# A change to a kernel

A Trainium2 kernel in raw Bass. Each change is traced through the code before it is run; then its result is given, and at the end why.

## The inputs

From the reference program:

~~~python
D_MODEL = 1024
BATCH = 1
SEQ = 256
DEPTH = 1
PLE_DIM = 256
D_FF = 2816
MLA_HEADS = 8
MLA_NOPE = 64
MLA_ROPE = 32
MLA_QK = MLA_NOPE + MLA_ROPE
MLA_V = 64
MLA_Q_RANK = 256
MLA_KV_RANK = 128
ROPE_THETA = 10000.0
DIFF_HEADS = 4
DIFF_QK = 64
DIFF_V = 2 * DIFF_QK
MIX_WIDTH = MLA_HEADS * MLA_V + DIFF_HEADS * DIFF_V
IN_SIZES = (MLA_Q_RANK, MLA_KV_RANK, MLA_ROPE,
            DIFF_HEADS * 2 * DIFF_QK, DIFF_HEADS * 2 * DIFF_QK, DIFF_HEADS * DIFF_V)
N_IN = sum(IN_SIZES)
IN_OFFSETS = [int(v) for v in np.cumsum(IN_SIZES)[:-1]]
Q_BLOCK = 128
EPS = 1e-6
DEPTH_2 = 2
N_EVEN = (DEPTH_2 + 1) // 2
N_ODD = DEPTH_2 // 2
HG_HEADS = 4
HG_DK = 128
HG_DV = 128
HG_WIDTH = HG_HEADS * HG_DK
HG_CHUNK = 32
CV_CH = D_MODEL - HG_HEADS * HG_DV
CV_K = 31
IN_COLS = 4 * HG_WIDTH + 2 * CV_CH
POOL_WINDOWS = (2, 4, 8, 16)
POOL_GROUPS = len(POOL_WINDOWS)
POOL_CH = D_MODEL // POOL_GROUPS
MEM_LEN = 256
XA_HEADS = 4
XA_DH = D_MODEL // XA_HEADS
LN_EPS = 1e-5
RMS_EPS = 1e-6
def setup_inputs(seed=0):
    out = dict(first_inputs(seed))
    for name, value in second_inputs(seed + 1).items():
        if name != "x":
            out[name + "_2"] = value
    return out
def setup_inputs(seed=0):
    import zlib
    import numpy as np
    out = dict(_drawn_inputs(seed))
    spreads = {}
    factors = {'g_ffn1': 5.415,
     'g_mix': 3.133,
     'g_q_lat': 8.0,
     'g_kv_lat': 8.0,
     'g_mla_q': 8.0,
     'g_mla_k': 8.0,
     'g_diff_q': 6.005,
     'g_diff_k': 6.309,
     'g_diff_sub': 5.774,
     'g_ffn2': 7.943,
     'g_ple_in': 8.0,
     'b_ple_gate': 8.0,
     'g_ple_out': 6.263,
     'lb_param_2': 6.795,
     'mem_ln_g_2': 8.0,
     'mem_ln_b_2': 5.492,
     'hg_norm_g_2': 8.0,
     'cv_b_2': 64.0,
     'cv_ln_g_2': 64.0,
     'cv_ln_b_2': 64.0,
     'pool_scale_2': 8.0}
    for name, (base, spread) in spreads.items():
        noise = np.random.default_rng([zlib.crc32(name.encode()), seed]).standard_normal(out[name].shape)
        drawn = base * np.exp(spread * noise) if base else spread * noise
        out[name] = __import__('jax').numpy.asarray(drawn.astype(out[name].dtype))
    for name, factor in factors.items():
        out[name] = (out[name] * factor).astype(out[name].dtype)
    return out
~~~

## The kernel

This version passes the check below. Parts that the changes do not touch are left out, as marked.

~~~python
import math
from contextlib import ExitStack
import numpy as np
import concourse.bass as bass
from concourse import mybir
F32 = mybir.dt.float32
F32R = mybir.dt.float32r
I32 = mybir.dt.int32
ALU = mybir.AluOpType
ACT = mybir.ActivationFunctionType
AX_X = mybir.AxisListType.X
P = 128
S = 256
D = 1024
DC = D // P
D_FF = 2816
FJ = D_FF // P
Q_RANK, KV_RANK = 256, 128
MLA_HEADS, NOPE, ROPE, MLA_V = 8, 64, 32, 64
DIFF_HEADS, DIFF_QK, DIFF_V = 4, 64, 128
HG_HEADS, HG_CHUNK = 4, 32
NCHUNK = S // HG_CHUNK
CV_CH, CV_K = 512, 31
CC = CV_CH // P
POOL_WINDOWS = (2, 4, 8, 16)
XA_HEADS = 4
ALPHA = 4 ** 0.25
LN_EPS, RMS_EPS = 1e-5, 1e-6
LAMBDA_INIT = 0.8 - 0.6 * math.exp(0.0)
SCALE_MLA = (NOPE + ROPE) ** -0.5
SCALE_DIFF = DIFF_QK ** -0.5
SCALE_XA = (D // XA_HEADS) ** -0.5
BIG = 3e38
MAGIC = float(0x5F3759DF)
TILES = 8
BLK = TILES * P
RAW = 6
RING = 3
FFN_BLOCKS = 3 * FJ
WARM = 22
LAYOUT = [("ffn1", FFN_BLOCKS), ("w_in", 16), ("mem0a", 2), ("kup", 1), ("vup", 1), ("mem0b", 1), ("qup", 2), ("mem0c", 13),
# ... lines 42 to 45 left out
FIRST = {}
COUNT = dict(LAYOUT)
NB = 0
# ... lines 49 to 51 left out
PRM = {}
NPRM = 0
# ... lines 54 to 59 left out
CST = {}
NCST = 0
# ... lines 62 to 68 left out
    def put(name, a):
        c[:a.shape[0], CST[name]:CST[name] + a.shape[1]] = a
# ... lines 71 to 102 left out
def build(nc, xT, memT, pT, prm_d, cst_d, w_d, out):
    with ExitStack() as ctx:
        def sb(name, shape, dt=F32):
            return ctx.enter_context(nc.sbuf_tensor(name, shape, dt))
        def sem(name):
            return ctx.enter_context(nc.semaphore(name))
        PB = [ctx.enter_context(nc.psum_tensor(f"bank{i}", [P, 512], F32)) for i in range(8)]
# ... lines 110 to 113 left out
        SX = S + 2
# ... lines 115 to 125 left out
        rstd = sb("rstd", [P, S])
        mu = sb("mu", [P, S])
        rlat = sb("rlat", [P, 512])
        rv = sb("rv", [P, 512])
        stat_sum = rv[:, :]
        rt = sb("rt", [P, 512])
        rows = sb("rows", [32, 512])
        small = sb("small", [P, 192])
        ARENA = 12544
# ... lines 135 to 146 left out
        wsum = [small[:, 184 + 4 * k:188 + 4 * k] for k in range(2)]
        def col(name, k=0, n=1, rows=P):
            return prm[0:rows, PRM[name] + k:PRM[name] + k + n]
        def const(name, a, n, rows=P):
            return cst[0:rows, CST[name] + a:CST[name] + a + n]
        ident = const("ident", 0, P)
        causal = const("causal", 0, P)
        def rows_of(name, h, rows=P):
            return const(name, 30 - 2 * h, 32, rows)
        def spread(h, n=P):
            return const("spread", h * P, n, 32)
        def region(at, *shape):
            n = 1
            for k in shape:
                n *= k
            v = arena[:, at:at + n]
            assert at + n <= ARENA
            if len(shape) == 2:
                v = v.rearrange("p (a b) -> p a b", b=shape[1])
            if len(shape) == 3:
                v = v.rearrange("p (a b c) -> p a b c", b=shape[1], c=shape[2])
            return v, at + n
# ... lines 169 to 190 left out
        UB = S + CV_K - 1
        NG = HG_HEADS * NCHUNK
        ub, at = region(0, CC, UB)
        conv, at = region(at, CC, S)
        ag, at = region(at, CC, S)
        s0 = at
        logf, at = region(at, HG_HEADS, S)
        eb, _ = region(s0, HG_HEADS, S)
        sc, _ = region(s0, 2, 512)
        s1 = at
        bsum, at = region(at, HG_HEADS, S)
        go_on, at = region(at, HG_HEADS, S)
        ho_sq_buf, _ = region(s1, HG_HEADS, S)
        s2 = at
        hk, at = region(at, HG_HEADS, S)
        hq, at = region(at, HG_HEADS, S)
        hv, at = region(at, 2, 512)
        s3 = at
        kt, at = region(at, HG_HEADS, S)
        kend_t, _ = region(s3, 2, 512)
        sig_g, at = region(at, HG_HEADS, S)
        hg, at = region(at, HG_HEADS, S)
        ho = ag
        conv_sig_buf = hq
        state = [xs[:, 4 * k:4 * k + 4, 1, :].rearrange("p c (n v) -> p c n v", v=P) for k in range(2)]
        def state_of(h, n):
            return state[h % 2][:, n // 2, n % 2, :]
        xq = q_mla
        WPAD = max(POOL_WINDOWS)
        win = []
        at = 0
        for _ in range(8):
            buf, at = region(at, 2, WPAD + S)
            win.append(buf)
        pool_p, at = region(at, DC, S)
        def sems(names):
            return [sem(n) for n in names.split()]
        x_in = [sem(f"x_in{k}") for k in range(2)]
# ... lines 229 to 249 left out
        e_plus, e_last, e_minus, e_end, qt_ready, kend_dif, kt_ready, kend = sems(
            "e_plus e_last e_minus e_end qt_ready kend_dif kt_ready kend")
        sc_ps, sc_ready, kend_ps, kend_tr, ds_ps, st_ready, ho_ps, ho_sq, ho_stat, ho_rows, ho_bc = sems(
            "sc_ps sc_ready kend_ps kend_tr ds_ps st_ready ho_ps ho_sq ho_stat ho_rows ho_bc")
        g_sig, g_silu, hy_f, hy_hi, hy_lo = sems("g_sig g_silu hy_f hy_hi hy_lo")
        conv_done, conv_sq, conv_stat, conv_t, conv_ln, cy_f, cy_hi, cy_lo = sems(
            "conv_done conv_sq conv_stat conv_t conv_ln cy_f cy_hi cy_lo")
        xq_evac, xo_hi, xo_lo, ln_ready, gb_hi, gb_lo, pool_chain, xn_pool, pool_ready, pool_hi, pool_lo = sems(
            "xq_evac xo_hi xo_lo ln_ready gb_hi gb_lo pool_chain xn_pool pool_ready pool_hi pool_lo")
        RES = {v: 8 * (v - 1) for v in range(1, 11)}
        NORMED = [0, 1, 2, 3, 5, 6, 7, 8, 9, 10]
        SQ = {v: 8 * k for k, v in enumerate(NORMED)}
        STAT = {v: k + 1 for k, v in enumerate(NORMED)}
        FILL = {v: 8 * k for k, v in enumerate([0, 1, 2, 3, 4, 5, 6, 8, 9])}
        SUM = {v: 6 * k for k, v in enumerate([2, 5, 6, 9])}
        LNQ = {v: k for k, v in enumerate([5, 6, 8, 9])}
        TR = {5: 0, 8: 8, 10: 16}
        XN = {5: 0, 7: 8, 8: 16, 10: 24}
        LN_COL = {5: 0, 6: 16, 7: 32, 8: 8, 9: 24, 10: 40}
        STAT_BANK = {0: 0, 1: 6, 2: 0, 3: 6, 5: 0, 6: 0, 7: 4, 8: 0, 9: 0, 10: 6}
        FREE = {1: FIRST["w_in"], "mix": FIRST["mem0a"], 2: FIRST["ffn2"], 3: FIRST["ple_proj"], 4: FIRST["mem1a"],
                "hy": FIRST["mem1b"], 5: FIRST["xa_q0"], "xo0": FIRST["xa_o0"], 6: FIRST["ffn3"], "pool": FIRST["mem1c"],
                8: FIRST["xa_q1"], "xo1": FIRST["xa_o1"], 9: FIRST["ffn4"]}
        POOL_BLOCKS = [(FIRST["w_in"], FIRST["ffn2"] + RING), (FIRST["ple_proj"], FIRST["ffn3"] + RING),
                       (FIRST["mem1c"], FIRST["ffn4"] + RING)]
        def pool_made(b):
            return sum(min(max(b - first, 0), end - first) for first, end in POOL_BLOCKS)
        def by_pool(b):
            return any(first <= b < end for first, end in POOL_BLOCKS)
        HEADS = [("diff", h, 0) for h in range(DIFF_HEADS)] + [("mla", h, 0) for h in range(MLA_HEADS)]
        NH = len(HEADS)
        XA = [[("xa", h, l) for h in range(XA_HEADS)] for l in range(2)]
        KV_FILL = (0, 1, 2, 3, 4, 8, 11)
        KV_FREE = 16 - len(KV_FILL)
        UP_BANK = (4, 5, 2, 3)
        PP_BANK = (4, 5, 7, 0)
        XQ_BANK = (6, 7, 4, 5, 6, 7, 6, 7)
        BC_BANK = (0, 1, 4, 5)
        def half(bank, k):
            return PB[bank][:, (k % 2) * S:(k % 2) * S + S]
        def bc(ap, n):
            return ap.rearrange("p (o s) -> p o s", o=1).broadcast_to([ap.shape[0], n, ap.shape[1]])
        def out_bank(n):
            return 4 + (n + 2) % 4
        def flat(ap):
            return ap.rearrange("p a b -> p (a b)")
# ... lines 296 to 318 left out
        def _(pool):
            def part_lo(b, i=0):
                pool.wait_ge(hi_ready, b + 1 + RAW * i)
                nc.gpsimd.tensor_tensor(w_lo[:, b % RING, :], w_raw[:, b % RAW, :], w_hi[:, b % RING, :].bitcast(F32),
                                        ALU.subtract).then_inc(lo_pool, 1)
            def normed(v):
# ... lines 325 to 327 left out
                for c in range(0, DC, 2):
                    w = xs[:, c:c + 2, 0, :]
                    nc.gpsimd.tensor_tensor(w, w, bc(rstd[:], 2), ALU.mult).then_inc(pool_chain, 1)
                    pool.wait_ge(pool_chain, 8 * k + c + 1)
                    nc.gpsimd.tensor_tensor(w, w, bc(mu[:], 2), ALU.add).then_inc(pool_chain, 1)
                    pool.wait_ge(pool_chain, 8 * k + c + 2)
                    for j in (c, c + 1):
# ... lines 335 to 351 left out
        def _(act):
            act.dma_start(prm[:], prm_d).then_inc(prm_in, 16)
            nb = [0]
            def part_hi(b, i=0):
                act.wait_ge(raw_in[b % RAW], 16 * (b // RAW + 1) + 16 * i)
                if b >= RING:
                    act.wait_ge(block_done, b - RING + 1 + RAW * i)
                nc.scalar.activation(w_hi[:, b % RING, :], w_raw[:, b % RAW, :], ACT.Copy).then_inc(hi_ready, 1)
            def behind(b, i=0):
                if b + RING < NB:
                    part_hi(b + RING, i)
            def blk():
                behind(nb[0])
                nb[0] += 1
                return nb[0] - 1
            def done(b, i=0):
                act.wait_ge(block_done, b + 1 + RAW * i)
            def square(v, c):
                act.wait_ge(res_ready, RES[v] + c + 1)
                nc.scalar.activation(xs[:, c, 1, :], xs[:, c, 0, :], ACT.Square).then_inc(sq_ready, 1)
            def rms_hi(v, g, c):
                if c == 0 and v:
                    act.wait_ge(block_done, FREE[v])
                nc.scalar.activation(x_hi[:, c, :], xs[:, c, 0, :], ACT.Copy, scale=col(g, c)).then_inc(xh_ready, 1)
            def ln_gain(v, c):
                act.wait_ge(t_ready, TR[v] + c + 1)
                at = LN_COL[v] + c
                g, h = (col("ln_g", at), col("ln_b", at)) if v == 10 else (ln_ga[:, at:at + 1], ln_ba[:, at:at + 1])
                nc.scalar.activation(xs[:, c, 0, :], xs[:, c, 0, :], ACT.Identity, scale=g, bias=h).then_inc(xn_ready, 1)
            def ln_hi(v):
                act.wait_ge(block_done, FREE[v])
                for k, name in enumerate(("ln_g", "ln_b")):
                    nc.scalar.activation(xw_hi[:, :, S + k:S + k + 1], col(name, LN_COL[v], DC).rearrange("p (c o) -> p c o", o=1),
                                         ACT.Copy).then_inc(gb_hi, 1)
                for c in range(DC):
                    nc.scalar.activation(x_hi[:, c, :], xs[:, c, 0, :], ACT.Copy, scale=col("ln_g", LN_COL[v] + c)).then_inc(xh_ready, 1)
            def ffn(f, b0):
                def sig(j, b, par, i=0):
                    act.wait_ge(ffn_z, FJ * f + j + 1 + 2 * i)
                    nc.scalar.activation(sig_buf[:, par, :], z_buf[:, par, :], ACT.Sigmoid).then_inc(ffn_sig, 1)
                def hidden_hi(j, par, i=0):
                    act.wait_ge(ffn_h, FJ * f + j + 1 + 2 * i)
                    nc.scalar.activation(h_hi[:, par, :], u_buf[:, par, :], ACT.Copy).then_inc(ffn_hh, 1)
                def step(j, b, par, i=0):
                    behind(b, i)
                    behind(b + 1, i)
                    sig(j, b + 1, par, i)
                    behind(b + 2, i)
                    hidden_hi(j, par, i)
# ... lines 401 to 409 left out
            def mem_blocks(l, lo, hi):
                for m in range(lo, hi):
                    b = blk()
                    if m < DC:
                        done(b)
                        nc.scalar.activation(k_mem[l][:, m, :], half(6 + m % 2, 0), ACT.Copy).then_inc(mem_evac, 1)
                    elif m % 2:
                        c = (m - DC) // 2
                        done(b)
                        nc.scalar.activation(v_mem[l][:, :, c * S:(c + 1) * S],
                                             PB[6 + c % 2][:, :].rearrange("p (t n) -> p t n", n=S),
                                             ACT.Copy).then_inc(mem_evac, 1)
# ... lines 422 to 435 left out
            def turned(n):
                act.wait_ge(t_ps, n + 1)
                nc.scalar.activation(flat(pt_buf[:, n % 2, :, :]), PB[2 + n % 2][:, :], ACT.Copy).then_inc(t_copy, 1)
# ... lines 439 to 617 left out
            for t in range(2):
                act.wait_ge(kend_ps, t + 1)
                nc.scalar.activation(kend_t[:, t, :], PB[2 + t][:, :], ACT.Copy).then_inc(kend_tr, 1)
            def gate_sigmoid(h):
                done(blk())
                nc.scalar.activation(sig_g[:, h, :], half(6 + h % 2, h // 2), ACT.Sigmoid).then_inc(g_sig, 1)
            gate_sigmoid(0)
            for h in range(HG_HEADS):
                if h < HG_HEADS - 1:
                    gate_sigmoid(h + 1)
                else:
                    mem_blocks(1, 2, 3)
                act.wait_ge(ho_ps, h + 1)
                nc.scalar.activation(ho[:, h, :], half(4 + h % 2, 0), ACT.Copy)
                nc.scalar.activation(ho_sq_buf[:, h, :], half(4 + h % 2, 0), ACT.Square).then_inc(ho_sq, 1)
            mem_blocks(1, 3, 4)
            for c in range(CC):
                act.wait_ge(conv_done, c + 1)
                nc.scalar.activation(xs[:, c, 1, :], conv[:, c, :], ACT.Square).then_inc(conv_sq, 1)
            mem_blocks(1, 4, 5)
            mem_blocks(1, 5, 6)
            for c in range(CC):
                act.wait_ge(conv_t, c + 1)
                nc.scalar.activation(conv_sig_buf[:, c, :], conv[:, c, :], ACT.Sigmoid, scale=col("cv_g", c), bias=col("cv_lnb", c))
                nc.scalar.activation(conv[:, c, :], conv[:, c, :], ACT.Identity, scale=col("cv_g", c),
                                     bias=col("cv_lnb", c)).then_inc(conv_ln, 1)
            act.wait_ge(block_done, FREE["hy"])
            for h in range(HG_HEADS):
                act.wait_ge(hy_f, h + 1)
                nc.scalar.activation(x_hi[:, h, :], ho[:, h, :], ACT.Copy).then_inc(hy_hi, 1)
            for c in range(CC):
                act.wait_ge(cy_f, c + 1)
                nc.scalar.activation(x_hi[:, 4 + c, :], conv[:, c, :], ACT.Copy).then_inc(cy_hi, 1)
            mem_blocks(1, 6, 7)
            for c in range(DC):
# ... lines 653 to 681 left out
        def _(dve):
            nb = [0]
            chain = [0]
            def link(ins):
                ins.then_inc(vec_chain, 1)
                chain[0] += 1
                dve.wait_ge(vec_chain, chain[0])
            def mark(ins):
                ins.then_inc(vec_chain, 1)
                chain[0] += 1
            def settle():
                dve.wait_ge(vec_chain, chain[0])
            def part_lo(b, i=0):
                if by_pool(b):
                    return
                dve.wait_ge(hi_ready, b + 1 + RAW * i)
                nc.vector.tensor_tensor(w_lo[:, b % RING, :], w_raw[:, b % RAW, :], w_hi[:, b % RING, :].bitcast(F32),
                                        ALU.subtract).then_inc(lo_ready, 1)
            def behind(b, i=0):
                if b + RING < NB:
                    part_lo(b + RING, i)
            def blk():
                behind(nb[0])
                nb[0] += 1
                return nb[0] - 1
            def done(b, i=0):
                dve.wait_ge(block_done, b + 1 + RAW * i)
            def low(dst, src, hi, signal):
                nc.vector.tensor_tensor(dst, src, hi.bitcast(F32), ALU.subtract).then_inc(signal, 1)
            def low_gain(dst, src, g, hi, signal):
                nc.vector.scalar_tensor_tensor(dst, src, g, hi.bitcast(F32), ALU.mult, ALU.subtract).then_inc(signal, 1)
            def rsqrt(y, v):
                rsqrt_guess(y, v)
                return rsqrt_steps(y, v, 3)
            def rsqrt_guess(y, v):
                t = rt[0:y.shape[0], 0:y.shape[1]]
                link(nc.vector.tensor_scalar(t.bitcast(I32), v.bitcast(I32), 1, None, ALU.logical_shift_right))
                link(nc.vector.tensor_scalar(y.bitcast(I32), t.bitcast(I32), -1.0, MAGIC, ALU.mult, ALU.add))
            def rsqrt_steps(y, v, steps):
                t = rt[0:y.shape[0], 0:y.shape[1]]
                for k in range(steps):
                    link(nc.vector.tensor_tensor(t, y, y, ALU.mult))
                    link(nc.vector.scalar_tensor_tensor(t, t, -0.5, v, ALU.mult, ALU.mult))
                    last = nc.vector.scalar_tensor_tensor(y, t, 1.5, y, ALU.add, ALU.mult)
                    if k < steps - 1:
                        link(last)
                return last
            def norm_rows(src, n):
                link(nc.vector.tensor_scalar(rv[0:32, 0:S], src, 1.0 / n, RMS_EPS, ALU.mult, ALU.add))
                return rsqrt(rows[:, 0:S], rv[0:32, 0:S])
            def rms_stat(v):
                dve.wait_ge(stat_ready, STAT[v])
                link(nc.vector.tensor_scalar(rv[:, 0:S], PB[STAT_BANK[v]][:, 0:S], 1.0 / D, RMS_EPS, ALU.mult, ALU.add))
                rsqrt(rstd[:], rv[:, 0:S]).then_inc(rstd_ready, 1)
                dve.wait_ge(rstd_ready, v + 1)
            def rms_lo(v, g, lo=0, hi=DC):
                for c in range(lo, hi):
                    dve.wait_ge(xh_ready, FILL[v] + c + 1)
                    low_gain(x_lo[:, c, :], xs[:, c, 0, :], col(g, c), x_hi[:, c, :], xl_ready)
            def ln_stat(bank, n, r, m):
                link(nc.vector.tensor_scalar(m, PB[bank][:, 0:S], 1.0 / n, None, ALU.mult))
                link(nc.vector.tensor_tensor(rt[:, 0:S], m, m, ALU.mult))
                link(nc.vector.scalar_tensor_tensor(rv[:, 0:S], PB[bank][:, S:2 * S], 1.0 / n, rt[:, 0:S], ALU.mult,
                                                    ALU.subtract))
                link(nc.vector.tensor_scalar(rv[:, 0:S], rv[:, 0:S], 0.0, LN_EPS, ALU.max, ALU.add))
                link(rsqrt(r, rv[:, 0:S]))
                return nc.vector.scalar_tensor_tensor(m, m, -1.0, r, ALU.mult, ALU.mult)
            def centre(view, c, r, m, signal):
                w = view[:, c:c + 2, :]
                link(nc.vector.tensor_tensor(w, w, bc(r, 2), ALU.mult))
                for k in range(2):
                    nc.vector.tensor_tensor(view[:, c + k, :], view[:, c + k, :], m, ALU.add).then_inc(signal, 1)
            def ln_operand(v):
                for k, name in enumerate(("ln_g", "ln_b")):
                    dve.wait_ge(gb_hi, 2 * LNQ[v] + k + 1)
                    low(xw_lo[:, :, S + k:S + k + 1], col(name, LN_COL[v], DC).rearrange("p (c o) -> p c o", o=1),
                        xw_hi[:, :, S + k:S + k + 1], gb_lo)
                for c in range(DC):
                    dve.wait_ge(xh_ready, FILL[v] + c + 1)
                    low_gain(x_lo[:, c, :], xs[:, c, 0, :], col("ln_g", LN_COL[v] + c), x_hi[:, c, :], xl_ready)
                dve.wait_ge(stat_ready, STAT[v])
                ln_stat(STAT_BANK[v], D, rstd[:], mu[:]).then_inc(ln_ready, 1)
                dve.wait_ge(ln_ready, LNQ[v] + 1)
            def update(c, src, alpha=1.0, scale_y=None):
                x = xs[:, c, 0, :]
                if scale_y is None:
                    ins = nc.vector.scalar_tensor_tensor(x, x, alpha, src, ALU.mult, ALU.add)
                else:
                    ins = nc.vector.scalar_tensor_tensor(x, src, scale_y, x, ALU.mult, ALU.add)
                ins.then_inc(res_ready, 1)
            def add_up(v, c):
                if not 1 <= c <= 6:
                    return
                dve.wait_ge(sq_ready, SQ[v] + c + 1)
                part = [xs[:, k, 1, :] if v == 2 else flat(xs[:, k, :, :]) for k in range(DC)]
                acc = stat_sum[:, 0:part[0].shape[1]]
                if c > 1:
                    dve.wait_ge(sum_ready, SUM[v] + c - 1)
                nc.vector.tensor_tensor(acc, part[0] if c == 1 else acc, part[c], ALU.add).then_inc(sum_ready, 1)
            def ffn(f, b0):
                def front(j, b, par, i=0):
# ... lines 783 to 785 left out
                    if f < 2:
                        nc.vector.tensor_tensor(z, gate_ps[:, 0:S], rstd[:], ALU.mult).then_inc(ffn_z, 1)
                        nc.vector.tensor_tensor(u, up_ps[:, 0:S], rstd[:], ALU.mult).then_inc(ffn_u, 1)
                        return
                    n, w = 2 * (FJ * (f - 2) + j) + 4 * i, wsum[par]
                    nc.vector.tensor_copy(w[:, 0:2], gate_ps[:, S:SX]).then_inc(ffn_w, 1)
                    nc.vector.tensor_copy(w[:, 2:4], up_ps[:, S:SX]).then_inc(ffn_w, 1)
                    nc.vector.tensor_tensor(z, gate_ps[:, 0:S], rstd[:], ALU.mult).then_inc(ffn_r, 1)
                    dve.wait_ge(ffn_w, n + 2)
                    nc.vector.tensor_scalar(c_buf[:, 0, :], mu[:], w[:, 0:1], w[:, 1:2], ALU.mult, ALU.add).then_inc(ffn_c, 1)
                    nc.vector.tensor_scalar(c_buf[:, 1, :], mu[:], w[:, 2:3], w[:, 3:4], ALU.mult, ALU.add).then_inc(ffn_c, 1)
                    dve.wait_ge(ffn_r, n + 1)
                    dve.wait_ge(ffn_c, n + 1)
                    nc.vector.tensor_tensor(z, z, c_buf[:, 0, :], ALU.add).then_inc(ffn_z, 1)
                    nc.vector.tensor_tensor(u, up_ps[:, 0:S], rstd[:], ALU.mult).then_inc(ffn_r, 1)
                    dve.wait_ge(ffn_r, n + 2)
                    dve.wait_ge(ffn_c, n + 2)
                    nc.vector.tensor_tensor(u, u, c_buf[:, 1, :], ALU.add).then_inc(ffn_u, 1)
                def back(j, par, i=0):
                    n = FJ * f + j + 1 + 2 * i
                    z, u = z_buf[:, par, :], u_buf[:, par, :]
                    dve.wait_ge(ffn_sig, n)
                    nc.vector.tensor_tensor(z, z, sig_buf[:, par, :], ALU.mult).then_inc(ffn_a, 1)
                    dve.wait_ge(ffn_a, n)
                    dve.wait_ge(ffn_u, n)
                    nc.vector.tensor_tensor(u, u, z, ALU.mult).then_inc(ffn_h, 1)
                def rest(j, par, i=0):
                    dve.wait_ge(ffn_hh, FJ * f + j + 1 + 2 * i)
                    low(h_lo[:, par, :], u_buf[:, par, :], h_hi[:, par, :], ffn_hl)
                def step(j, b, par, i=0):
                    behind(b, i)
                    behind(b + 1, i)
                    front(j, b + 1, par, i)
                    back(j, par, i)
                    behind(b + 2, i)
                    rest(j, par, i)
# ... lines 822 to 849 left out
            def mem_blocks(lo, hi):
                for m in range(lo, hi):
                    blk()
# ... lines 853 to 888 left out
            def head_lo(n, head):
                kind, h, l = head
                o = PB[4 + n % 2]
                if kind == "mla":
                    r = slice(MLA_V * (h % 2), MLA_V * (h % 2) + MLA_V)
                    dve.wait_ge(mla_hi, h + 1)
                    low(x_lo[r, h // 2, :], o[r, 0:S], x_hi[r, h // 2, :], mla_lo)
                elif kind == "xa":
                    dve.wait_ge(xo_hi, XA_HEADS * l + h + 1)
                    low(x_lo[:, 2 * h:2 * h + 2, :], o[:, :].rearrange("p (c s) -> p c s", s=S), x_hi[:, 2 * h:2 * h + 2, :],
                        xo_lo)
# ... lines 900 to 953 left out
            for n in range(16):
                b = blk()
                if n < 12:
                    done(b)
                    dst = lat[:, n, :] if n < 4 else dq[:, n - 4, :] if n < 8 else dk[:, n - 8, :]
                    nc.vector.tensor_tensor(dst, half(4 + n % 4, 0), rstd[:], ALU.mult).then_inc(win_evac, 1)
                if n < 2:
                    dve.wait_ge(lat_hi, n + 1)
# ... lines 962 to 966 left out
                if n == 7:
# ... lines 968 to 972 left out
                    dve.wait_ge(lat_sq, 3)
                    nc.vector.tensor_tensor(lat[:, 2, :], lat[:, 2, :], rlat[:, S:2 * S], ALU.mult).then_inc(kvn_ready, 1)
                if n == 10:
                    dve.wait_ge(mem_stat, 1)
# ... lines 977 to 995 left out
            dve.wait_ge(diff_stat, 1)
            norm_rows(PB[3][0:32, 0:S], DIFF_QK).then_inc(diff_rows, 1)
            dve.wait_ge(lam_exp, 1)
            link(nc.vector.tensor_tensor(neg_lam, lam_e[:, 1:2], lam_e[:, 0:1], ALU.subtract))
# ... lines 1000 to 1012 left out
            for k in range(2):
                done(blk())
                for h in range(4 * k, 4 * k + 4):
                    nc.vector.tensor_tensor(q_mla[:, h, :], half(UP_BANK[h // 2], h), rlat[:, 0:S], ALU.mult).then_inc(qup_evac, 1)
            mem_blocks(3, 4)
            for i in range(2 * DIFF_HEADS):
# ... lines 1019 to 1023 left out
            link(nc.vector.tensor_scalar(rv[0:32, :], PB[2][0:32, :], const("row_scale", 0, 1, 32), RMS_EPS, ALU.mult, ALU.add))
            rsqrt(rows[:, :], rv[0:32, :]).then_inc(mla_rows, 1)
            mem_blocks(5, 8)
            dve.wait_ge(kr_bc, 1)
# ... lines 1028 to 1042 left out
            for i in range(NH + 3):
# ... lines 1044 to 1057 left out
                if i == 11:
                    rsqrt_steps(rows[:, 0:S], rv[0:32, 0:S], 1).then_inc(do_rows, 1)
                if i == 12:
                    for h in range(DIFF_HEADS):
# ... lines 1062 to 1082 left out
            def embed(c):
                dve.wait_ge(gate_sig, c + 1)
                link(nc.vector.tensor_tensor(gate[:, c, :], gate[:, c, :], pp[:, c, :], ALU.mult))
                nc.vector.tensor_tensor(xs[:, c, 0, :], xs[:, c, 0, :], gate[:, c, :], ALU.add).then_inc(res_ready, 1)
            rms_stat(3)
            for c in range(DC):
                b = blk()
                done(b)
                nc.vector.tensor_tensor(gate[:, c, :], half(4 + c % 4, 0), rstd[:], ALU.mult).then_inc(gate_z, 1)
                if c == 0:
                    dve.wait_ge(pp_stat, 1)
# ... lines 1094 to 1109 left out
            def conv_taps(n):
                for _ in range(min(n, CC * CV_K - sum(taps))):
                    c = [c for c in range(CC) if taps[c] < CV_K and sum(taps) >= comes[c]]
                    c = c[1] if len(c) > 1 and c[0] == last[0] else c[0]
                    k, last[0] = taps[c], c
                    src, w = ub[:, c, k:k + S], col("cv_w", c * CV_K + k)
                    if k == 0:
                        dve.wait_ge(u_ready, c + 1)
                        ins = nc.vector.tensor_scalar(conv[:, c, :], src, w, col("cv_b", c), ALU.mult, ALU.add)
                    else:
                        dve.wait_ge(vec_chain, made[c])
                        ins = nc.vector.scalar_tensor_tensor(conv[:, c, :], src, w, conv[:, c, :], ALU.mult, ALU.add)
                    if k < CV_K - 1:
                        mark(ins)
                        made[c] = chain[0]
                    else:
                        ins.then_inc(conv_done, 1)
                    taps[c] += 1
# ... lines 1128 to 1161 left out
            for t in range(2):
                mark(nc.vector.tensor_scalar(sc[:, t, :], PB[t][:, :], BIG, -BIG, ALU.min, ALU.max))
            settle()
            for t in range(2):
                s = sc[:, t, :].rearrange("p (h q) -> p h q", q=P)
                nc.vector.tensor_tensor(s, s, bc(causal, HG_HEADS), ALU.mult).then_inc(sc_ready, 1)
            conv_taps(6)
            def silu(c):
                dve.wait_ge(g_sig, c + 1)
                nc.vector.tensor_tensor(hg[:, c, :], half(6 + c % 2, c // 2), sig_g[:, c, :], ALU.mult).then_inc(g_silu, 1)
            for h in range(HG_HEADS):
                blk()
# ... lines 1174 to 1176 left out
                    dve.wait_ge(ho_ps, h - 1)
                dve.wait_ge(e_last, 1)
                dve.wait_ge(ds_ps, (NCHUNK - 1) * (h + 1))
                mark(nc.vector.tensor_copy(state_of(h, 1), PB[0][:, 0:P]))
                for n in range(1, NCHUNK - 1):
                    settle()
                    ins = nc.vector.scalar_tensor_tensor(state_of(h, n + 1), state_of(h, n),
                                                         decay[:, h * NCHUNK + n:h * NCHUNK + n + 1],
                                                         PB[n % 4][:, n // 4 * P:n // 4 * P + P], ALU.mult, ALU.add)
                    if n < NCHUNK - 2:
                        mark(ins)
                ins.then_inc(st_ready, 1)
                conv_taps(3)
            mem_blocks(2, 3)
            conv_taps(CC * CV_K)
            dve.wait_ge(ho_stat, 1)
            norm_rows(PB[0][0:32, 0:S], P).then_inc(ho_rows, 1)
            mem_blocks(3, 4)
            dve.wait_ge(conv_stat, 1)
            link(ln_stat(3, CV_CH, rstd[:], mu[:]))
            mem_blocks(4, 5)
            for c in range(0, CC, 2):
                centre(conv, c, rstd[:], mu[:], conv_t)
            mem_blocks(5, 6)
            dve.wait_ge(g_silu, HG_HEADS)
            for h in range(HG_HEADS):
                dve.wait_ge(ho_bc, h // 2 + 1)
                mark(nc.vector.scalar_tensor_tensor(ho[:, h, :], ho[:, h, :], col("hg_g", h), half(1 - h // 2, h),
                                                    ALU.mult, ALU.mult))
            settle()
            for h in range(HG_HEADS):
                nc.vector.tensor_tensor(ho[:, h, :], ho[:, h, :], hg[:, h, :], ALU.mult).then_inc(hy_f, 1)
            for h in range(HG_HEADS):
                dve.wait_ge(hy_hi, h + 1)
                low(x_lo[:, h, :], ho[:, h, :], x_hi[:, h, :], hy_lo)
            for k in range(CC + 1):
                if k < CC:
                    dve.wait_ge(conv_ln, k + 1)
                    nc.vector.tensor_tensor(conv[:, k, :], conv[:, k, :], conv_sig_buf[:, k, :], ALU.mult).then_inc(cy_f, 1)
                if k:
                    c = k - 1
                    dve.wait_ge(cy_hi, c + 1)
                    low(x_lo[:, 4 + c, :], conv[:, c, :], x_hi[:, 4 + c, :], cy_lo)
            mem_blocks(6, 7)
            for c in range(DC):
                b = blk()
                done(b)
# ... lines 1224 to 1228 left out
            for buf in win:
                mark(nc.vector.memset(buf[:, :, 0:WPAD], 0.0))
            dve.wait_ge(stat_ready, STAT[7])
            link(ln_stat(STAT_BANK[7], D, rstd[:], mu[:]))
            def window_means(g, src):
                w, x2, dst = POOL_WINDOWS[g], xs[:, 2 * g:2 * g + 2, 0, :], pool_p[:, 2 * g:2 * g + 2, :]
                mark(nc.vector.tensor_tensor(dst[:, :, 0:w], src[:, :, WPAD:WPAD + w], bc(const("inv_count", 16 * g, w), 2), ALU.mult))
                mark(nc.vector.scalar_tensor_tensor(dst[:, :, w:], src[:, :, WPAD + w:], 1.0 / w, x2[:, :, w:], ALU.mult,
                                                    ALU.subtract))
                settle()
                nc.vector.tensor_tensor(dst[:, :, 0:w], dst[:, :, 0:w], x2[:, :, 0:w], ALU.subtract).then_inc(pool_ready, 1)
            def pool_low(lo, hi):
                for c in range(lo, hi):
                    dve.wait_ge(pool_hi, c + 1)
                    low_gain(x_lo[:, c, :], pool_p[:, c, :], col("ln_g", LN_COL[7] + c), x_hi[:, c, :], pool_lo)
            for g in range(4):
                x2, (dst, other) = xs[:, 2 * g:2 * g + 2, 0, :], (win[2 * g], win[2 * g + 1])
                link(nc.vector.tensor_tensor(x2, x2, bc(rstd[:], 2), ALU.mult))
                link(nc.vector.tensor_tensor(x2, x2, bc(mu[:], 2), ALU.add))
                mark(nc.vector.tensor_copy(dst[:, :, WPAD:WPAD + 1], x2[:, :, 0:1]))
                link(nc.vector.tensor_tensor(dst[:, :, WPAD + 1:], x2[:, :, 1:], x2[:, :, 0:S - 1], ALU.add))
                settle()
                for k in range(1, g + 1):
                    src, dst, other, d = dst, other, dst, 1 << k
# ... lines 1253 to 1266 left out
            dve.wait_ge(stat_ready, STAT[10])
            link(ln_stat(STAT_BANK[10], D, rstd[:], mu[:]))
            for c in range(0, DC, 2):
                centre(xs[:, :, 0, :], c, rstd[:], mu[:], t_ready)
        @block.tensor
        def _(pe):
            nb = [0]
            def blk():
                nb[0] += 1
                return nb[0] - 1
            def arrived(b, i=0):
                if by_pool(b):
                    pe.wait_ge(lo_pool, pool_made(b + 1))
                else:
                    pe.wait_ge(lo_ready, b + 1 - pool_made(b) + RAW * i)
            def three(out, wh, wl, xh, xl, start=False, stop=False):
                nc.tensor.matmul(out, wh, xh, start=start, stop=False, skip_group_check=True)
                nc.tensor.matmul(out, wh, xl, start=False, stop=False, skip_group_check=True)
                return nc.tensor.matmul(out, wl, xh, start=False, stop=stop, skip_group_check=True)
            def tile(b, n, w=P):
                s = slice(n * P, n * P + w)
                return w_hi[:, b % RING, s], w_lo[:, b % RING, s]
            def chunk(b, out, hi, lo, ready=None, i=0):
                arrived(b, i)
                for k in range(TILES):
                    if ready:
                        ready(k)
                    ins = three(out, *tile(b, k), hi[:, k, :], lo[:, k, :], start=k == 0, stop=k == TILES - 1)
                ins.then_inc(block_done, 1)
            def two_chunks(b, outs, hi, lo, ready, order=range(TILES)):
                arrived(b)
                arrived(b + 1)
                for k in order:
                    ready(k)
                    for w in range(2):
                        ins = three(outs[w], *tile(b + w, k), hi[:, k, :], lo[:, k, :], start=k == order[0], stop=k == order[-1])
                        if k == order[-1]:
                            ins.then_inc(block_done, 1)
            def values(b, bank, part, hi, lo):
                arrived(b)
                for t in range(2):
                    for k in range(4):
                        wh, wl = tile(b, 2 * k, S)
                        xh, xl = (a[:, 4 * part + k, t * P:(t + 1) * P] for a in (hi, lo))
                        ins = three(half(bank, t), xh, xl, wh, wl, start=part == 0 and t == 0 and k == 0,
                                    stop=part == 1 and k == 3)
                ins.then_inc(block_done, 1)
            def stat_rms(v, lo=0, hi=DC):
                for c in range(lo, hi):
                    stat_chunk(v, c, S)
            def stat_chunk(v, c, n):
                pe.wait_ge(sq_ready, SQ[v] + c + 1)
                src = xs[:, c, 1, :] if n == S else flat(xs[:, c, :, :])
                ins = nc.tensor.matmul(PB[STAT_BANK[v]][:, 0:n], ones, src, start=c == 0, stop=c == DC - 1)
                if c == DC - 1:
                    ins.then_inc(stat_ready, 1)
            def operand(v):
                def ready(k):
                    if k == 0 and v in LNQ:
                        pe.wait_ge(gb_lo, 2 * LNQ[v] + 2)
                    pe.wait_ge(xl_ready, FILL[v] + k + 1)
                return ready
            def ffn(f, b0, v):
                width, xin_hi, xin_lo = (S, x_hi, x_lo) if f < 2 else (SX, xw_hi, xw_lo)
                def pair(b, par, ready=None, i=0):
                    outs = PB[4 + 2 * par][:, 0:width], PB[5 + 2 * par][:, 0:width]
                    if ready:
                        two_chunks(b, outs, xin_hi, xin_lo, ready)
                    else:
                        chunk(b, outs[0], xin_hi, xin_lo, None, i)
                        chunk(b + 1, outs[1], xin_hi, xin_lo, None, i)
                def down(j, b, par, i=0, first=False, last=False):
                    arrived(b, i)
                    pe.wait_ge(ffn_hl, FJ * f + j + 1 + 2 * i)
                    for n in range(DC):
                        ins = three(half(n // 2, n), *tile(b, n), h_hi[:, par, :], h_lo[:, par, :],
                                    start=first and n % 2 == 0, stop=last)
                        if last and n in (1, 3, 5):
                            ins.then_inc(y_ready, 1)
                    ins.then_inc(block_done, 1)
                if f == 0:
                    ready = operand(v)
                    def halves(k):
                        if k == 4:
                            stat_rms(0, 0, 4)
                        ready(k)
# ... lines 1353 to 1368 left out
            def mem_blocks(l, lo, hi):
                for m in range(lo, hi):
                    b = blk()
                    o = m if m < DC else DC + (m - DC) // 2
                    if o >= 2:
                        pe.wait_ge(mem_evac, 12 * l + o - 1)
                    if m < DC:
                        chunk(b, half(6 + m % 2, 0), m_hi, m_lo,
                              (lambda k: pe.wait_ge(mem_lo, k + 1)) if l == 0 and m == 0 else None)
                    else:
                        values(b, 6 + o % 2, m % 2, m_hi, m_lo)
# ... lines 1380 to 1403 left out
            def turn(n):
                pe.wait_ge(s_prob, n + 1)
                if n >= 2:
                    pe.wait_ge(t_copy, n - 1)
                for k in range(2):
                    for t in range(2):
                        ins = nc.tensor.transpose(PB[2 + n % 2][:, k * S + t * P:k * S + (t + 1) * P],
                                                  e_buf[:, 2 * (n % 2), t, k * P:(k + 1) * P], ident)
                ins.then_inc(t_ps, 1)
            def weighted(n, head):
# ... lines 1414 to 1438 left out
                ins.then_inc(o_ps, 1)
            def row_sums(dst, name, h, src, start, stop):
                return nc.tensor.matmul(dst, rows_of(name, h, src.shape[0]), src, start=start, stop=stop)
            def projection(v, ready, order=range(DC)):
# ... lines 1443 to 1484 left out
            pe.wait_ge(res_ready, RES[1] + DC)
            nc.tensor.matmul(PB[3][:, 0:2], ones, lam_p, start=True, stop=True).then_inc(lam_ps, 1)
            for n in range(16):
                b = blk()
# ... lines 1489 to 1565 left out
            for h in range(MLA_HEADS):
                row_sums(PB[2][0:32, S:2 * S], "rows_half", h, sq_k[0:NOPE, h, :], h == 0, False)
            row_sums(PB[2][0:32, S:2 * S], "rows_rope", 8, kr_sq, False, True).then_inc(mla_stat, 1)
            mem_blocks(0, 5, 8)
            pe.wait_ge(mla_rows, 1)
            nc.tensor.matmul(half(3, 0), spread(8), rows[:, S:2 * S], start=True, stop=True).then_inc(kr_bc, 1)
            for h in range(MLA_HEADS):
                if h % 2 == 0:
# ... lines 1574 to 1577 left out
            pe.wait_ge(kr_n, 1)
            nc.tensor.matmul(half(3, 1), const("fold", 0, P), lat[:, 3, :], start=True, stop=True).then_inc(kr_fold, 1)
            mem_blocks(0, 8, KV_FREE)
            for h in range(MLA_HEADS):
# ... lines 1582 to 1617 left out
            def mixed(k):
                if k < 4:
                    pe.wait_ge(mla_lo, 2 * k + 2)
                else:
                    pe.wait_ge(do_lo, k - 3)
# ... lines 1623 to 1677 left out
            for t in range(2):
                s = slice(t * P, (t + 1) * P)
                for h in range(HG_HEADS):
                    ins = nc.tensor.matmul(PB[t][:, h * P:(h + 1) * P], kt[:, h, s], hq[:, h, s], start=True, stop=True)
            ins.then_inc(sc_ps, 1)
            pe.wait_ge(kend, 1)
# ... lines 1684 to 1687 left out
            def output_gate(h):
                if h >= 2:
                    pe.wait_ge(g_silu, h - 1)
                chunk(blk(), half(6 + h % 2, h // 2), x_hi, x_lo)
            pe.wait_ge(v_copy, 2)
            output_gate(0)
            for h in range(HG_HEADS):
# ... lines 1695 to 1698 left out
                for n in range(NCHUNK - 1):
                    r, t = slice(n % 4 * HG_CHUNK, (n % 4 + 1) * HG_CHUNK), n // 4
                    nc.tensor.matmul(PB[n % 4][:, t * P:(t + 1) * P], kend_t[r, t, h * P:(h + 1) * P],
                                     hv[r, t, h * P:(h + 1) * P], start=True, stop=True).then_inc(ds_ps, 1)
                if h < HG_HEADS - 1:
                    output_gate(h + 1)
                else:
                    pe.wait_ge(g_silu, h)
                    mem_blocks(1, 2, 3)
                pe.wait_ge(st_ready, h + 1)
                if h >= 2:
                    pe.wait_ge(ho_sq, h - 1)
                o = PB[4 + h % 2]
                for t in range(2):
                    nc.tensor.matmul(o[:, t * P:(t + 1) * P], hv[:, t, h * P:(h + 1) * P], sc[:, t, h * P:(h + 1) * P],
                                     start=t == 0, stop=False, skip_group_check=True)
                for n in range(1, NCHUNK):
                    s = slice(n * HG_CHUNK, (n + 1) * HG_CHUNK)
                    ins = nc.tensor.matmul(o[:, s], state_of(h, n), hq[:, h, s], start=False, stop=True, skip_group_check=True)
                ins.then_inc(ho_ps, 1)
            pe.wait_ge(g_silu, HG_HEADS)
            mem_blocks(1, 3, 4)
            for h in range(HG_HEADS):
                pe.wait_ge(ho_sq, h + 1)
                ins = row_sums(PB[0][0:32, 0:S], "rows_all", h, ho_sq_buf[:, h, :], h == 0, h == HG_HEADS - 1)
            ins.then_inc(ho_stat, 1)
            for c in range(CC):
                pe.wait_ge(conv_done, c + 1)
                nc.tensor.matmul(half(3, 0), ones, conv[:, c, :], start=c == 0, stop=c == CC - 1)
            for c in range(CC):
                pe.wait_ge(conv_sq, c + 1)
                ins = nc.tensor.matmul(half(3, 1), ones, xs[:, c, 1, :], start=c == 0, stop=c == CC - 1)
            ins.then_inc(conv_stat, 1)
            mem_blocks(1, 4, 5)
            pe.wait_ge(ho_rows, 1)
            for h in range(HG_HEADS):
                ins = nc.tensor.matmul(half(1 - h // 2, h), spread(h), rows[:, 0:S], start=True, stop=True)
                if h % 2:
                    ins.then_inc(ho_bc, 1)
            mem_blocks(1, 5, 7)
            pe.wait_ge(mem_evac, 19)
            projection(5, lambda k: pe.wait_ge(hy_lo, k + 1) if k < 4 else pe.wait_ge(cy_lo, k - 3))
            memory_attention(0)
            ffn(2, FIRST["ffn3"], 6)
            for c in range(DC):
                stat_chunk(7, c, 2 * S)
            mem_blocks(1, 7, 16)
            for g in range(2):
                b = blk()
                arrived(b)
                if g == 1:
                    pe.wait_ge(mem_evac, 24)
# ... lines 1751 to 1762 left out
def columns(w):
    k, n = w.shape[0] // P, w.shape[1] // P
    return w.reshape(k, P, n, P).transpose(2, 1, 0, 3).reshape(n, P, k * P)
def row_values(w):
    n = w.shape[1] // S
    return w.reshape(2, 4, P, n, S).transpose(3, 0, 2, 1, 4).reshape(2 * n, P, 4 * S)
def ffn_blocks(gate, up, down):
    g, u, d = columns(gate), columns(up), down.reshape(FJ, P, D)
    blocks = [g[0], u[0]]
    for j in range(1, FJ):
        blocks += [g[j], u[j], d[j - 1]]
    return np.stack(blocks + [d[FJ - 1]])
def rope_swapped(a):
    h = ROPE // 2
    return np.concatenate([a[..., h:], a[..., :h]], -1)
# ... lines 1778 to 1817 left out
def small_parameters(x):
    prm = np.zeros((P, NPRM), np.float32)
    def put(name, a, k=0):
        a = a.reshape(-1, P).T if a.size >= P else a.reshape(-1, 1)
        prm[:a.shape[0], PRM[name] + k:PRM[name] + k + a.shape[1]] = a
# ... lines 1823 to 1831 left out
    for name in ("g_diff_q", "g_diff_k"):
        put(name, np.tile(x[name][0], 2))
# ... lines 1834 to 1841 left out
def features_first(a, chunks):
    return np.ascontiguousarray(a.reshape(S, chunks, P).transpose(2, 1, 0))
def kernel(**inputs):
# ... lines 1845 to 1850 left out
    args = [nc.dram_tensor(f"{name}_d", a.shape, mybir.dt.from_np(a.dtype), kind="ExternalInput").ap() for name, a in arrays.items()]
    out = nc.dram_tensor("out_d", (P, DC, S), F32, kind="ExternalOutput").ap()
# ... lines 1853 to 1857 left out
~~~

## The check

Each version is built for the chip and then run in the instruction-level simulator with its race detector on. The run must end, and the outputs must be finite and agree with the reference within bounds. A version can fail by a data race, a semaphore race, a deadlock, NaN or inf, wrong values, a read of memory that it has not written, or a refusal by the build. The simulator fills memory that was never written with NaN and refuses most reads of bytes that still belong to an earlier tile. The race detector takes semaphore waits and drains, with what follows from them, as order. Queue order serves between TensorE's matmuls and transposes, except in the row-tile case below; on another engine it does not order a compute instruction's write after an earlier compute instruction's read, whatever the distance. It also counts as data races, when nothing orders them, two engines on one PSUM bank and 32-partition quadrant, reads included; two matmuls from different row tiles of one tiling mode into one bank and quadrant; and two Pool instructions in which different Q7 cores both read or both write the same 16 partitions, the cores being counted from each operand's start partition. A wait on an engine's compute instruction covers its earlier compute instructions. Most reads of SBUF or PSUM bytes last written under another tensor's name are refused, padding included.

## Change 1, to the kernel above

~~~diff
--- before.py
+++ after.py
@@ -210,6 +210,7 @@
         kend_t, _ = region(s3, 2, 512)
         sig_g, at = region(at, HG_HEADS, S)
         hg, at = region(at, HG_HEADS, S)
+        ho_r = rlat[0:32, S:2 * S]
         ho = ag
         conv_sig_buf = hq
         state = [xs[:, 4 * k:4 * k + 4, 1, :].rearrange("p c (n v) -> p c n v", v=P) for k in range(2)]
@@ -739,13 +740,15 @@
                     dve.wait_ge(xh_ready, FILL[v] + c + 1)
                     low_gain(x_lo[:, c, :], xs[:, c, 0, :], col(g, c), x_hi[:, c, :], xl_ready)
             def ln_stat(bank, n, r, m):
+                ln_sums(bank, n, m)
+                link(rsqrt(r, rv[:, 0:S]))
+                return nc.vector.scalar_tensor_tensor(m, m, -1.0, r, ALU.mult, ALU.mult)
+            def ln_sums(bank, n, m):
                 link(nc.vector.tensor_scalar(m, PB[bank][:, 0:S], 1.0 / n, None, ALU.mult))
                 link(nc.vector.tensor_tensor(rt[:, 0:S], m, m, ALU.mult))
                 link(nc.vector.scalar_tensor_tensor(rv[:, 0:S], PB[bank][:, S:2 * S], 1.0 / n, rt[:, 0:S], ALU.mult,
                                                     ALU.subtract))
                 link(nc.vector.tensor_scalar(rv[:, 0:S], rv[:, 0:S], 0.0, LN_EPS, ALU.max, ALU.add))
-                link(rsqrt(r, rv[:, 0:S]))
-                return nc.vector.scalar_tensor_tensor(m, m, -1.0, r, ALU.mult, ALU.mult)
             def centre(view, c, r, m, signal):
                 w = view[:, c:c + 2, :]
                 link(nc.vector.tensor_tensor(w, w, bc(r, 2), ALU.mult))
@@ -1189,23 +1192,26 @@
                 conv_taps(3)
             mem_blocks(2, 3)
             conv_taps(CC * CV_K)
-            dve.wait_ge(ho_stat, 1)
-            norm_rows(PB[0][0:32, 0:S], P).then_inc(ho_rows, 1)
-            mem_blocks(3, 4)
-            dve.wait_ge(conv_stat, 1)
-            link(ln_stat(3, CV_CH, rstd[:], mu[:]))
-            mem_blocks(4, 5)
-            for c in range(0, CC, 2):
-                centre(conv, c, rstd[:], mu[:], conv_t)
-            mem_blocks(5, 6)
+            link(nc.vector.memset(rv[:, S:2 * S], 1.0))
             dve.wait_ge(g_silu, HG_HEADS)
             for h in range(HG_HEADS):
+                dve.wait_ge(ho_sq, h + 1)
+                mark(nc.vector.tensor_tensor(ho[:, h, :], ho[:, h, :], hg[:, h, :], ALU.mult))
+            mem_blocks(3, 5)
+            dve.wait_ge(conv_stat, 1)
+            ln_sums(3, CV_CH, mu[:])
+            dve.wait_ge(ho_stat, 1)
+            link(nc.vector.tensor_scalar(rv[0:32, S:2 * S], PB[0][0:32, 0:S], 1.0 / P, RMS_EPS, ALU.mult, ALU.add))
+            rsqrt(rlat[:], rv[:]).then_inc(ho_rows, 1)
+            dve.wait_ge(ho_rows, 1)
+            link(nc.vector.scalar_tensor_tensor(mu[:], mu[:], -1.0, rlat[:, 0:S], ALU.mult, ALU.mult))
+            for c in range(0, CC, 2):
+                centre(conv, c, rlat[:, 0:S], mu[:], conv_t)
+            mem_blocks(5, 6)
+            for h in range(HG_HEADS):
                 dve.wait_ge(ho_bc, h // 2 + 1)
-                mark(nc.vector.scalar_tensor_tensor(ho[:, h, :], ho[:, h, :], col("hg_g", h), half(1 - h // 2, h),
-                                                    ALU.mult, ALU.mult))
-            settle()
-            for h in range(HG_HEADS):
-                nc.vector.tensor_tensor(ho[:, h, :], ho[:, h, :], hg[:, h, :], ALU.mult).then_inc(hy_f, 1)
+                nc.vector.scalar_tensor_tensor(ho[:, h, :], ho[:, h, :], col("hg_g", h), half(1 - h // 2, h),
+                                               ALU.mult, ALU.mult).then_inc(hy_f, 1)
             for h in range(HG_HEADS):
                 dve.wait_ge(hy_hi, h + 1)
                 low(x_lo[:, h, :], ho[:, h, :], x_hi[:, h, :], hy_lo)
@@ -1716,12 +1722,6 @@
                     s = slice(n * HG_CHUNK, (n + 1) * HG_CHUNK)
                     ins = nc.tensor.matmul(o[:, s], state_of(h, n), hq[:, h, s], start=False, stop=True, skip_group_check=True)
                 ins.then_inc(ho_ps, 1)
-            pe.wait_ge(g_silu, HG_HEADS)
-            mem_blocks(1, 3, 4)
-            for h in range(HG_HEADS):
-                pe.wait_ge(ho_sq, h + 1)
-                ins = row_sums(PB[0][0:32, 0:S], "rows_all", h, ho_sq_buf[:, h, :], h == 0, h == HG_HEADS - 1)
-            ins.then_inc(ho_stat, 1)
             for c in range(CC):
                 pe.wait_ge(conv_done, c + 1)
                 nc.tensor.matmul(half(3, 0), ones, conv[:, c, :], start=c == 0, stop=c == CC - 1)
@@ -1729,10 +1729,15 @@
                 pe.wait_ge(conv_sq, c + 1)
                 ins = nc.tensor.matmul(half(3, 1), ones, xs[:, c, 1, :], start=c == 0, stop=c == CC - 1)
             ins.then_inc(conv_stat, 1)
-            mem_blocks(1, 4, 5)
+            for h in range(HG_HEADS):
+                pe.wait_ge(ho_sq, h + 1)
+                ins = row_sums(PB[0][0:32, 0:S], "rows_all", h, ho_sq_buf[:, h, :], h == 0, h == HG_HEADS - 1)
+            ins.then_inc(ho_stat, 1)
+            pe.wait_ge(g_silu, HG_HEADS)
+            mem_blocks(1, 3, 5)
             pe.wait_ge(ho_rows, 1)
             for h in range(HG_HEADS):
-                ins = nc.tensor.matmul(half(1 - h // 2, h), spread(h), rows[:, 0:S], start=True, stop=True)
+                ins = nc.tensor.matmul(half(1 - h // 2, h), spread(h), ho_r, start=True, stop=True)
                 if h % 2:
                     ins.then_inc(ho_bc, 1)
             mem_blocks(1, 5, 7)
~~~

### Trace

1. Hunks, in the diff's order.
   - `ho_r = rlat[0:32, S:2 * S]`: a new view of the SBUF tensor `rlat` [128, 512].
   - `ln_stat` is split. `ln_sums(bank, n, m)` takes the mean and variance lines, and `ln_stat` calls it and then does the rsqrt and the shift.
   - DVE tail of the HG section: a memset of `rv[:, S:2S]`, the product `ho*hg` moved ahead of the norm, `mem_blocks(3, 4)` and `(4, 5)` merged into `(3, 5)`, one 512-wide rsqrt into `rlat` that signals `ho_rows`, `centre` taking `rlat[:, 0:S]`, and the last product signalling `hy_f`.
   - PE: the block with `g_silu`, `mem_blocks(1, 3, 4)` and the `ho_stat` row sums is removed from before the `conv` sums.
   - PE: after `conv_stat` come the row sums, the `g_silu` wait and `mem_blocks(1, 3, 5)`. The spread matmul then reads `ho_r`.
   - No hunk touches the ACT stream.

2. `ln_stat` split. The order is still mean, square, variance, clamp, rsqrt, shift, each through `link`. The callers for versions 5 to 10 see the same instructions, so nothing changes for them.

3. New names and operands. Is `ho_r` written before it is read, under the name `rlat`? `rsqrt(rlat[:], rv[:]).then_inc(ho_rows, 1)` writes all 512 columns, and PE has `pe.wait_ge(ho_rows, 1)` before the spread matmul. `rt` is [128, 512], so the temporary fits. `rv[:, 0:S]` is filled by `ln_sums`. `rv[:, S:2S]` is filled with 1.0 on 128 partitions, then rows 0 to 31 are overwritten from PB[0] through `link`. Partitions 32 to 127 therefore hold 1.0 and give a finite rsqrt. The spread matmul has 32 contraction rows on both operands, as before. This place is sound.

4. The earlier `ho*hg` product. Does ACT finish `ho[:, h, :]` first? ACT issues the Copy into `ho` and then the Square with `.then_inc(ho_sq, 1)`. DVE waits `ho_sq` at h+1 (1, 2, 3, 4), and a wait on an engine's compute instruction covers its earlier compute instructions. `hg` is DVE's own, and `dve.wait_ge(g_silu, HG_HEADS)` stands before the loop. PE reads `ho_sq_buf`, not `ho`, so the squares are not disturbed. The later product by `hg_g` and the broadcast needs the first product complete: the `link` calls after those marks wait for `vec_chain` at the running total, which includes them. Algebraically the three factors only change order.

5. PSUM banks of the moved PE work. `half(3, 0)` is written after `conv_done`. DVE's state steps that read PB[3] precede that, and PE has waited `st_ready` for head 3 (value 4). The row sums into PB[0] come after the same waits. No two engines meet in these banks on the printed lines.

6. PE's removed block and its counterparts. The old PE order after the head loop was: `g_silu` ≥ 4, block m=3, `ho_sq` waits, row sums, `conv_done` waits, `conv_sq` waits, block m=4. The new order is: `conv_done` waits (1 to 4), `conv_sq` waits (1 to 4), `ho_sq` waits, `g_silu` ≥ 4, blocks m=3 and m=4. Block m=3 now stands behind `conv_sq`. Who raises `conv_sq`, and after what?

7. The ACT stream after its head loop reads:
   - `mem_blocks(1, 3, 4)`
   - `for c in range(CC):` with `act.wait_ge(conv_done, c + 1)` and the Square `.then_inc(conv_sq, 1)`
   - `mem_blocks(1, 4, 5)`, `mem_blocks(1, 5, 6)`.

   All four `conv_sq` increments follow `mem_blocks(1, 3, 4)` in ACT's program. A sequencer runs one instruction stream, so a wait that is not met holds everything behind it.

8. What ACT waits for inside `mem_blocks(1, 3, 4)`. Let b be the block number of m=3. `b = blk()` calls `behind(b)`, which calls `part_hi(b + 3)` (b + RING < NB, since ffn3 and ffn4 lie ahead). That has `act.wait_ge(block_done, b - RING + 1 + RAW * i)` with b+3 for b, so `block_done` ≥ b+1. Then, as m=3 < DC=8, `done(b)` waits `block_done` ≥ b+1 again. Both need block b itself to be finished on PE.

9. Do ACT's and PE's block numbers agree here? Within the printed section ACT takes `gate_sigmoid(0)` to `gate_sigmoid(3)` and then `mem_blocks(1, 2, 3)`. PE takes `output_gate(0)` to `output_gate(3)` and then `mem_blocks(1, 2, 3)`. The next block on each is m=3, so b is the same. `block_done` is raised once per block by PE, in block order, so with b blocks finished it stands at b. The value b+1 comes only from `chunk(b, ...)` in `mem_blocks(1, 3, 5)`.

10. Can any other path break it? PE runs its four `conv` matmuls once DVE has raised `conv_done` to 4. It then reaches `pe.wait_ge(conv_sq, 1)` with `conv_sq` at 0. ACT has run its head-3 Square (`ho_sq` = 4) and stands at `block_done` ≥ b+1 with the count at b. PE needs ACT's first conv Square, and ACT needs PE's block m=3. Pool at this point only prepares weight low parts and raises neither semaphore. DVE gets through the `ho*hg` products and `mem_blocks(3, 5)`, then stops at `conv_stat` ≥ 1, which PE raises after `conv_sq`. No printed increment can end this, and it does not depend on timing.

11. The remaining DVE order, briefly. `conv_taps(CC * CV_K)` finishes before the new waits, and `ho_sq` = 4 needs only ACT's head loop. DVE adds no cycle of its own.

12. Weighing. The new views, the widened rsqrt and the reordered products are each closed by a named wait. The moved PE blocks are not: ACT keeps `mem_blocks(1, 3, 4)` ahead of the conv squares, while PE now takes that block after them. The cycle PE → `conv_sq` → ACT → `block_done` → PE is certain on every schedule, and no race was found before it. The forecast is a deadlock.

Verdict before the run: it deadlocks (chance of passing: 3 in 100).

### Result

The version deadlocked.

~~~text
DeadlockException: Deadlock detected!
simulate(): machine quiescent with 48 timeline(s) still parked — deadlock:
  core 0 I-10065: parked on SemWait { wait: SyncWait { sync_type: semaphore, id: 117, ant_name: Some("block_done"), wait_mode: sem_ge_reg, wait_value: None, wait_reg: Some("SP_tmp_98") }, receive_overhead_ns: 0 }
  core 0 I-1229: parked on SemWait { wait: SyncWait { sync_type: semaphore, id: 117, ant_name: Some("block_done"), wait_mode: sem_ge_imm, wait_value: Some(214), wait_reg: None }, receive_overhead_ns: 8 }
  core 0 I-233: parked on SemWait { wait: SyncWait { sync_type: semaphore, id: 114, ant_name: Some("hi_ready"), wait_mode: sem_ge_reg, wait_value: None, wait_reg: Some("Pool_tmp_230") }, receive_overhead_ns: 35 }
  core 0 I-3248: parked on SemWait { wait: SyncWait { sync_type: semaphore, id: 239, ant_name: Some("conv_stat"), wait_mode: sem_ge_imm, wait_value: Some(1), wait_reg: None }, receive_overhead_ns: 7 }
[cut]
~~~

## Trying a fix

Step 10 holds: the wait for `block_done` at 214 is likely ACT's for block m=3, b=213, and DVE's `conv_stat` at 1 is unmet. The cut message hides PE. ACT must issue the conv squares first, matching PE; this keeps the change's merged blocks.

~~~diff
--- before.py
+++ after.py
@@ -632,9 +632,8 @@
                 nc.scalar.activation(ho[:, h, :], half(4 + h % 2, 0), ACT.Copy)
                 nc.scalar.activation(ho_sq_buf[:, h, :], half(4 + h % 2, 0), ACT.Square).then_inc(ho_sq, 1)
-            mem_blocks(1, 3, 4)
             for c in range(CC):
                 act.wait_ge(conv_done, c + 1)
                 nc.scalar.activation(xs[:, c, 1, :], conv[:, c, :], ACT.Square).then_inc(conv_sq, 1)
-            mem_blocks(1, 4, 5)
+            mem_blocks(1, 3, 5)
             mem_blocks(1, 5, 6)
             for c in range(CC):
~~~

The squares need only `conv_done`, which DVE raises without block m=3, so PE can reach that block. Its weight parts were prepared up to three blocks ahead. The squares overwrite state storage in `xs`, but ACT has already waited for `ho_ps` at 4, after the last state reads. Counts stay equal. The remaining risk is an ordering in left-out lines or a second fault in the reused `rlat`, `rv` and `ho`. Chance of passing: 88 in 100.

The patched version passed the check.

The run confirms that the patched order ends without deadlock or reported race and with values in bounds; the patched version was not run on a chip. It cures the fault. Given up is ACT's chance to evacuate block m=3 and prepare `part_hi(b + 3)` before the conv squares. Restoring PE's earlier m=3 would also serve, but takes back part of the merge. Assigning 214 to ACT, with b=213, rests on left-out lines.

## Why change 1 failed

The rule that decides is that each engine follows its own instruction stream, so an unmet wait holds all the waits and increments behind it. The cycle comes from the code's own waits. Before the change, PE ran block m=3 ahead of its `conv_sq` waits, in the order in which ACT took them, and that protected the same ACT lines.

A chip would hang too (not run): the Trainium skill's page "Debugging Trainium Hangs" lists an unsatisfiable set of semaphore waits as a cause of hangs.

The trace in hindsight. Steps 6 to 10 decided it, and they hold. Step 2 is wrong in one detail: `ln_stat` returns the shift without `link`, and in `ln_operand` the shift is signalled and waited for through `ln_ready`; the split leaves that unchanged. The deadlock settles step 10's question: no other path broke the cycle. Step 9 matched the block numbers only from the printed section, so equal streams before it were assumed; the results agree. The orders and banks in steps 4 and 5 are supported by the patched version, which keeps those lines and passed, though no run tested them alone.

To carry over. When a block of work moves past a wait on one engine, compare its place in every other engine's stream that waits for the same block, and check that no engine must wait for it, directly or through another engine, before the increment that is now waited for ahead of it.
